# Clearing of the transposed inverse buffers `TT` by the Pool engine at the start of the gated-delta stage

A Trainium2 kernel in raw Bass, reviewed for correctness before it was run.

## The reference

~~~python
import math
import jax, jax.numpy as jnp
from jax import lax
import numpy as np
D_MODEL = 1024
BATCH = 1
SEQ = 1024
DEPTH = 2
D_MIX = D_MODEL
A_WIDTH = D_MIX // 2
A_GROUPS = 8
A_GDIM = A_WIDTH // A_GROUPS
CHUNK = 128
B_HEADS = 8
HEAD_DIM = (D_MIX - A_WIDTH) // B_HEADS
B_WIDTH = B_HEADS * HEAD_DIM
IDX_HEADS = 8
IDX_DIM = HEAD_DIM
TOPK_MAX = 256
Q_BLOCK = 128
ROPE_THETA = 10000.0
LN_EPS = 1e-5
ALPHA = (2.0 * DEPTH) ** 0.25
BETA = (8.0 * DEPTH) ** -0.25
SPLITS = (A_WIDTH, A_WIDTH, A_WIDTH, B_WIDTH, HEAD_DIM, HEAD_DIM, B_WIDTH,
          IDX_HEADS * IDX_DIM, IDX_DIM, IDX_HEADS)
D_IN = sum(SPLITS)
SPLIT_POINTS = tuple(int(p) for p in np.cumsum(SPLITS)[:-1])
def layer_norm(x, g=None, b=None):
    xf = x.astype(jnp.float32)
    mu = jnp.mean(xf, axis=-1, keepdims=True)
    var = jnp.mean(jnp.square(xf - mu), axis=-1, keepdims=True)
    y = (xf - mu) * lax.rsqrt(var + LN_EPS)
    if g is not None:
        y = y * g.astype(jnp.float32) + b.astype(jnp.float32)
    return y.astype(x.dtype)
def rope_tables(positions):
    inv_freq = ROPE_THETA ** (-jnp.arange(0, HEAD_DIM, 2, dtype=jnp.float32) / HEAD_DIM)
    ang = positions.astype(jnp.float32)[..., None] * inv_freq
    return jnp.cos(ang), jnp.sin(ang)
def apply_rope(x, cos, sin):
    x1, x2 = jnp.split(x.astype(jnp.float32), 2, axis=-1)
    return jnp.concatenate([x1 * cos - x2 * sin, x2 * cos + x1 * sin], axis=-1).astype(x.dtype)
def spatial_gating_unit(u, v, g_v, b_v, w_s, b_s):
    bn, s, _ = v.shape
    vn = layer_norm(v, g_v, b_v).reshape(bn, s // CHUNK, CHUNK, A_GROUPS, A_GDIM)
    causal = jnp.tril(jnp.ones((CHUNK, CHUNK), dtype=bool))
    w_m = jnp.where(causal[None], w_s, jnp.zeros_like(w_s))
    mixed = jnp.einsum('gts,bcsgd->bctgd', w_m, vn) + b_s.T[:, :, None]
    return u * mixed.reshape(bn, s, A_WIDTH)
def sparse_attention(q, k, v, q_idx, k_idx, w_idx):
    bn, s, _, _ = q.shape
    top = min(TOPK_MAX, s // 4)
    n_blk = s // Q_BLOCK
    key_pos = jnp.arange(s)
    attn_scale = HEAD_DIM ** -0.5
    w_scaled = w_idx * (IDX_HEADS ** -0.5)
    gather = jax.vmap(lambda tab, idx: tab[idx])
    def block(i):
        start = i * Q_BLOCK
        qb = lax.dynamic_slice_in_dim(q, start, Q_BLOCK, axis=1)
        qib = lax.dynamic_slice_in_dim(q_idx, start, Q_BLOCK, axis=1)
        wb = lax.dynamic_slice_in_dim(w_scaled, start, Q_BLOCK, axis=1)
        qpos = start + jnp.arange(Q_BLOCK)
        causal = key_pos[None, :] <= qpos[:, None]
        logits = jnp.einsum('bthd,bsd->bths', qib, k_idx) * (IDX_DIM ** -0.5)
        score = jnp.einsum('bth,bths->bts', wb, jax.nn.relu(logits)).astype(jnp.float32)
        score = jnp.where(causal[None], score, -jnp.inf)
        _, idx = lax.top_k(score, top)
        valid = idx <= qpos[None, :, None]
        k_sel = gather(k, idx)
        v_sel = gather(v, idx)
        sc = jnp.einsum('bthd,btkd->bthk', qb, k_sel).astype(jnp.float32) * attn_scale
        sc = jnp.where(valid[:, :, None, :], sc, -jnp.inf)
        p = jax.nn.softmax(sc, axis=-1).astype(v.dtype)
        return jnp.einsum('bthk,btkd->bthd', p, v_sel)
    out = lax.map(block, jnp.arange(n_blk))
    return out.transpose(1, 0, 2, 3, 4).reshape(bn, s, B_WIDTH)
def hybrid_layer(x, cond, cos, sin, w_ada, b_ada, w_in, v_norm_g, v_norm_b,
                 w_spatial, b_spatial, w_out, ln_g, ln_b):
    bn, s, _ = x.shape
    mod = cond @ w_ada + b_ada
    shift, scale, gate = jnp.split(mod, 3, axis=-1)
    h = layer_norm(x) * (1.0 + scale[:, None, :]) + shift[:, None, :]
    proj = h @ w_in
    u, v, z_a, q, k, val, z_b, q_idx, k_idx, w_idx = jnp.split(proj, SPLIT_POINTS, axis=-1)
    y_a = jax.nn.silu(z_a) * spatial_gating_unit(u, v, v_norm_g, v_norm_b, w_spatial, b_spatial)
    cq, sq = cos[:, :, None, :], sin[:, :, None, :]
    q = apply_rope(q.reshape(bn, s, B_HEADS, HEAD_DIM), cq, sq)
    k = apply_rope(k, cos, sin)
    q_idx = apply_rope(q_idx.reshape(bn, s, IDX_HEADS, IDX_DIM), cq, sq)
    k_idx = apply_rope(k_idx, cos, sin)
    y_b = jax.nn.silu(z_b) * sparse_attention(q, k, val, q_idx, k_idx, w_idx)
    y = jnp.concatenate([y_a, y_b], axis=-1) @ w_out
    return layer_norm(ALPHA * x + gate[:, None, :] * y, ln_g, ln_b)
def first_inputs(seed: int = 0) -> dict:
    key = jax.random.key(seed)
    ks = jax.random.split(key, 14)
    f32 = jnp.float32
    x = jax.random.normal(ks[0], (BATCH, SEQ, D_MODEL), f32)
    c = jax.random.normal(ks[1], (BATCH, D_MODEL), f32)
    offs = jax.random.randint(ks[2], (BATCH, 1), 0, 1024, dtype=jnp.int32)
    positions = (offs + jnp.arange(SEQ, dtype=jnp.int32)[None, :]).astype(jnp.int32)
    w_ada = 0.5 * D_MODEL ** -0.5 * jax.random.normal(ks[3], (DEPTH, D_MODEL, 3 * D_MODEL), f32)
    gate_one = jnp.concatenate([jnp.zeros((2 * D_MODEL,), f32), jnp.ones((D_MODEL,), f32)])
    b_ada = gate_one[None] + 0.02 * jax.random.normal(ks[4], (DEPTH, 3 * D_MODEL), f32)
    w_in = D_MODEL ** -0.5 * jax.random.normal(ks[5], (DEPTH, D_MODEL, D_IN), f32)
    v_norm_g = 1.0 + 0.02 * jax.random.normal(ks[6], (DEPTH, A_WIDTH), f32)
    v_norm_b = 0.02 * jax.random.normal(ks[7], (DEPTH, A_WIDTH), f32)
    w_spatial = CHUNK ** -0.5 * jax.random.normal(ks[8], (DEPTH, A_GROUPS, CHUNK, CHUNK), f32)
    b_spatial = 1.0 + 0.02 * jax.random.normal(ks[9], (DEPTH, A_GROUPS, CHUNK), f32)
    xavier = math.sqrt(2.0 / (D_MIX + D_MODEL))
    w_out = BETA * xavier * jax.random.normal(ks[10], (DEPTH, D_MIX, D_MODEL), f32)
    ln_g = 1.0 + 0.02 * jax.random.normal(ks[11], (DEPTH, D_MODEL), f32)
    ln_b = 0.02 * jax.random.normal(ks[12], (DEPTH, D_MODEL), f32)
    return {"x": x, "c": c, "positions": positions, "w_ada": w_ada, "b_ada": b_ada,
            "w_in": w_in, "v_norm_g": v_norm_g, "v_norm_b": v_norm_b,
            "w_spatial": w_spatial, "b_spatial": b_spatial, "w_out": w_out,
            "ln_g": ln_g, "ln_b": ln_b}
def first_block(x, c, positions, w_ada, b_ada, w_in, v_norm_g, v_norm_b,
              w_spatial, b_spatial, w_out, ln_g, ln_b):
    cos, sin = rope_tables(positions)
    cond = jax.nn.silu(c)
    for l in range(DEPTH):
        x = hybrid_layer(x, cond, cos, sin, w_ada[l], b_ada[l], w_in[l], v_norm_g[l], v_norm_b[l],
                         w_spatial[l], b_spatial[l], w_out[l], ln_g[l], ln_b[l])
    return x
DEPTH_2 = 1
GRID_W = 64
PLE_DIM = 256
ATT_HEADS = 8
ATT_KV_HEADS = 2
HEAD_DIM_2 = 128
DN_HEADS = 8
DN_DK = 128
DN_DV = 128
CONV_K = 5
CHUNK_2 = 64
EPS = 1e-6
ATT_W = ATT_HEADS * HEAD_DIM_2
KV_W = ATT_KV_HEADS * HEAD_DIM_2
DN_KW = DN_HEADS * DN_DK
DN_VW = DN_HEADS * DN_DV
IN_SIZES = (ATT_W, KV_W, KV_W, ATT_W,
            DN_KW, DN_KW, DN_VW, 2 * DN_HEADS, 2 * DN_HEADS, DN_VW,
            D_MODEL, D_MODEL)
IN_W = ATT_W + 2 * KV_W + ATT_W + 2 * DN_KW + DN_VW + 4 * DN_HEADS + DN_VW + 2 * D_MODEL
def rms_norm(x, w):
    xf = x.astype(jnp.float32)
    y = xf * lax.rsqrt(jnp.mean(xf * xf, axis=-1, keepdims=True) + EPS)
    return (y * w.astype(jnp.float32)).astype(x.dtype)
def l2_norm(x):
    xf = x.astype(jnp.float32)
    return xf * lax.rsqrt(jnp.sum(xf * xf, axis=-1, keepdims=True) + EPS)
def split_cols(t):
    outs, start = [], 0
    for size in IN_SIZES:
        outs.append(t[..., start:start + size])
        start += size
    return outs
def axial_rope_angles(seq_len):
    rows = seq_len // GRID_W
    row = jnp.broadcast_to(jnp.arange(rows)[:, None], (rows, GRID_W)).reshape(seq_len)
    col = jnp.broadcast_to(jnp.arange(GRID_W)[None, :], (rows, GRID_W)).reshape(seq_len)
    n_freq = HEAD_DIM_2 // 4
    inv_freq = ROPE_THETA ** (-jnp.arange(n_freq, dtype=jnp.float32) / n_freq)
    ang = jnp.concatenate([row.astype(jnp.float32)[:, None] * inv_freq,
                           col.astype(jnp.float32)[:, None] * inv_freq], axis=-1)
    return jnp.cos(ang), jnp.sin(ang)
def apply_rope_2(x, cos, sin):
    xf = x.astype(jnp.float32).reshape(*x.shape[:-1], HEAD_DIM_2 // 2, 2)
    x0, x1 = xf[..., 0], xf[..., 1]
    out = jnp.stack([x0 * cos - x1 * sin, x0 * sin + x1 * cos], axis=-1)
    return out.reshape(x.shape).astype(x.dtype)
def gqa_attention(q, k, v):
    B, Hq, S, D = q.shape
    G = Hq // ATT_KV_HEADS
    nb = S // Q_BLOCK
    qb = q.reshape(B, ATT_KV_HEADS, G, nb, Q_BLOCK, D).transpose(3, 0, 1, 2, 4, 5)
    scale = D ** -0.5
    def block(qi):
        s = jnp.einsum('bkgqd,bksd->bkgqs', qi, k).astype(jnp.float32) * scale
        pr = jax.nn.softmax(s, axis=-1).astype(v.dtype)
        return jnp.einsum('bkgqs,bksd->bkgqd', pr, v)
    o = lax.map(block, qb)
    return o.transpose(1, 2, 3, 0, 4, 5).reshape(B, Hq, S, D)
def short_conv(x, w):
    C = x.shape[-1]
    return lax.conv_general_dilated(
        x, w[:, None, :].astype(x.dtype), window_strides=(1,),
        padding=((CONV_K // 2, CONV_K // 2),),
        dimension_numbers=('NWC', 'WIO', 'NWC'), feature_group_count=C)
def chunk_gated_delta_rule(q, k, v, g, beta):
    B, H, S, DK = q.shape
    DV = v.shape[-1]
    n = S // CHUNK_2
    q = q.reshape(B, H, n, CHUNK_2, DK)
    k = k.reshape(B, H, n, CHUNK_2, DK)
    v = v.reshape(B, H, n, CHUNK_2, DV)
    beta = beta.reshape(B, H, n, CHUNK_2)
    g = jnp.cumsum(g.reshape(B, H, n, CHUNK_2), axis=-1)
    tril = jnp.tril(jnp.ones((CHUNK_2, CHUNK_2), dtype=bool))
    eye = jnp.eye(CHUNK_2, dtype=jnp.float32)
    decay = jnp.exp(jnp.where(tril, g[..., :, None] - g[..., None, :], -jnp.inf))
    k_beta = k * beta[..., None]
    v_beta = v * beta[..., None]
    L = jnp.tril(jnp.einsum('bhncd,bhnjd->bhncj', k_beta, k) * decay, -1)
    T = lax.linalg.triangular_solve(eye + L, jnp.broadcast_to(eye, L.shape),
                                    left_side=True, lower=True, unit_diagonal=True)
    u = jnp.einsum('bhncj,bhnjv->bhncv', T, v_beta)
    w = jnp.einsum('bhncj,bhnjd->bhncd', T, k_beta * jnp.exp(g)[..., None])
    a_intra = jnp.einsum('bhncd,bhnjd->bhncj', q, k) * decay
    def step(state, xs):
        q_c, k_c, u_c, w_c, g_c, a_c = xs
        g_last = g_c[..., -1]
        v_new = u_c - jnp.einsum('bhcd,bhdv->bhcv', w_c, state)
        o = (jnp.einsum('bhcd,bhdv->bhcv', q_c * jnp.exp(g_c)[..., None], state)
             + jnp.einsum('bhcj,bhjv->bhcv', a_c, v_new))
        k_dec = k_c * jnp.exp(g_last[..., None] - g_c)[..., None]
        state = state * jnp.exp(g_last)[..., None, None] + jnp.einsum('bhcd,bhcv->bhdv', k_dec, v_new)
        return state, o
    front = lambda t: jnp.moveaxis(t, 2, 0)
    xs = (front(q), front(k), front(u), front(w), front(g), front(a_intra))
    state0 = jnp.zeros((B, H, DK, DV), jnp.float32)
    _, o = lax.scan(step, state0, xs)
    return jnp.moveaxis(o, 0, 2).reshape(B, H, S, DV)
def bidir_gated_deltanet(q, k, v, g, beta):
    flip = lambda t: jnp.flip(t, axis=2)
    o_f = chunk_gated_delta_rule(q, k, v, g[0], beta[0])
    o_b = flip(chunk_gated_delta_rule(flip(q), flip(k), flip(v), flip(g[1]), flip(beta[1])))
    return o_f + o_b
def second_inputs(seed: int = 0) -> dict:
    key = jax.random.key(seed)
    ks = jax.random.split(key, 20)
    nrm = lambda k, shape, scale: jax.random.normal(k, shape, jnp.float32) * scale
    gain = lambda k, shape: 1.0 + 0.02 * jax.random.normal(k, shape, jnp.float32)
    dt = jnp.exp(jax.random.uniform(ks[8], (DEPTH_2, 2, DN_HEADS), jnp.float32,
                                    math.log(1e-3), math.log(1e-1)))
    return {
        'x': nrm(ks[0], (BATCH, SEQ, D_MODEL), 1.0),
        'p': nrm(ks[1], (DEPTH_2, BATCH, SEQ, PLE_DIM), 1.0),
        'norm_pre': gain(ks[2], (DEPTH_2, D_MODEL)),
        'w_in': nrm(ks[3], (DEPTH_2, D_MODEL, IN_W), D_MODEL ** -0.5),
        'q_norm': gain(ks[4], (DEPTH_2, HEAD_DIM_2)),
        'k_norm': gain(ks[5], (DEPTH_2, HEAD_DIM_2)),
        'conv_w': nrm(ks[6], (DEPTH_2, CONV_K, 2 * DN_KW + DN_VW), CONV_K ** -0.5),
        'a_log': jnp.log(jax.random.uniform(ks[7], (DEPTH_2, 2, DN_HEADS), jnp.float32, 1.0, 16.0)),
        'dt_bias': dt + jnp.log(-jnp.expm1(-dt)),
        'dn_norm': gain(ks[9], (DEPTH_2, DN_DV)),
        'w_br_att': nrm(ks[10], (DEPTH_2, ATT_W, D_MODEL), ATT_W ** -0.5),
        'w_br_dn': nrm(ks[11], (DEPTH_2, DN_VW, D_MODEL), DN_VW ** -0.5),
        'w_out': nrm(ks[12], (DEPTH_2, D_MODEL, D_MODEL), D_MODEL ** -0.5),
        'norm_post': gain(ks[13], (DEPTH_2, D_MODEL)),
        'w_ple_proj': nrm(ks[14], (DEPTH_2, PLE_DIM, D_MODEL), PLE_DIM ** -0.5),
        'w_ple_gate': nrm(ks[15], (DEPTH_2, D_MODEL, D_MODEL), D_MODEL ** -0.5),
        'ple_norm': gain(ks[16], (DEPTH_2, D_MODEL)),
    }
def second_block(x, p, norm_pre, w_in, q_norm, k_norm, conv_w, a_log, dt_bias, dn_norm,
              w_br_att, w_br_dn, w_out, norm_post, w_ple_proj, w_ple_gate, ple_norm):
    B, S, _ = x.shape
    cos, sin = axial_rope_angles(S)
    heads = lambda t, nh, hd: t.reshape(B, S, nh, hd).transpose(0, 2, 1, 3)
    for i in range(DEPTH_2):
        h = rms_norm(x, norm_pre[i])
        (aq, ak, av, az, dq, dk, dv, db, da, dz, gate_att, gate_dn) = split_cols(h @ w_in[i])
        q = apply_rope_2(rms_norm(heads(aq, ATT_HEADS, HEAD_DIM_2), q_norm[i]), cos, sin)
        k = apply_rope_2(rms_norm(heads(ak, ATT_KV_HEADS, HEAD_DIM_2), k_norm[i]), cos, sin)
        v = heads(av, ATT_KV_HEADS, HEAD_DIM_2)
        o_att = gqa_attention(q, k, v).transpose(0, 2, 1, 3).reshape(B, S, ATT_W)
        y_att = (o_att * jax.nn.silu(az)) @ w_br_att[i]
        qkv = jax.nn.silu(short_conv(jnp.concatenate([dq, dk, dv], axis=-1), conv_w[i]))
        cq, ck, cv = qkv[..., :DN_KW], qkv[..., DN_KW:2 * DN_KW], qkv[..., 2 * DN_KW:]
        qd = l2_norm(heads(cq, DN_HEADS, DN_DK)) * (DN_DK ** -0.5)
        kd = l2_norm(heads(ck, DN_HEADS, DN_DK))
        vd = heads(cv, DN_HEADS, DN_DV).astype(jnp.float32)
        da4 = da.astype(jnp.float32).reshape(B, S, 2, DN_HEADS)
        db4 = db.astype(jnp.float32).reshape(B, S, 2, DN_HEADS)
        g = -jnp.exp(a_log[i].astype(jnp.float32)) * jax.nn.softplus(da4 + dt_bias[i].astype(jnp.float32))
        beta = jax.nn.sigmoid(db4)
        g = g.transpose(2, 0, 3, 1)
        beta = beta.transpose(2, 0, 3, 1)
        o_dn = bidir_gated_deltanet(qd, kd, vd, g, beta).astype(x.dtype)
        o_dn = rms_norm(o_dn.transpose(0, 2, 1, 3), dn_norm[i]).reshape(B, S, DN_VW)
        y_dn = (o_dn * jax.nn.silu(dz)) @ w_br_dn[i]
        mix = (jax.nn.sigmoid(gate_att) * y_att + jax.nn.sigmoid(gate_dn) * y_dn) @ w_out[i]
        x = x + rms_norm(mix, norm_post[i])
        e = p[i] @ w_ple_proj[i]
        x = x + rms_norm(jax.nn.sigmoid(x @ w_ple_gate[i]) * e, ple_norm[i])
    return x
def setup_inputs(seed=0):
    out = dict(first_inputs(seed))
    for name, value in second_inputs(seed + 1).items():
        if name != "x":
            out[name + "_2"] = value
    return out
def reference(
    x, c, positions, w_ada, b_ada, w_in, v_norm_g, v_norm_b, w_spatial, b_spatial, w_out, ln_g,
    ln_b, p_2, norm_pre_2, w_in_2, q_norm_2, k_norm_2, conv_w_2, a_log_2, dt_bias_2, dn_norm_2,
    w_br_att_2, w_br_dn_2, w_out_2, norm_post_2, w_ple_proj_2, w_ple_gate_2, ple_norm_2,
):
    x = first_block(
        x, c, positions, w_ada, b_ada, w_in, v_norm_g, v_norm_b, w_spatial, b_spatial, w_out,
        ln_g, ln_b,
    )
    return second_block(
        x, p_2, norm_pre_2, w_in_2, q_norm_2, k_norm_2, conv_w_2, a_log_2, dt_bias_2, dn_norm_2,
        w_br_att_2, w_br_dn_2, w_out_2, norm_post_2, w_ple_proj_2, w_ple_gate_2, ple_norm_2,
    )
_drawn_inputs = setup_inputs
def setup_inputs(seed=0):
    import zlib
    import numpy as np
    out = dict(_drawn_inputs(seed))
    spreads = {}
    factors = {'v_norm_g': 8.0,
     'v_norm_b': 8.0,
     'b_spatial': 8.0,
     'norm_pre_2': 2.885,
     'q_norm_2': 8.0,
     'k_norm_2': 8.0,
     'dn_norm_2': 21.26,
     'norm_post_2': 13.985,
     'ple_norm_2': 18.176}
    for name, (base, spread) in spreads.items():
        noise = np.random.default_rng([zlib.crc32(name.encode()), seed]).standard_normal(out[name].shape)
        drawn = base * np.exp(spread * noise) if base else spread * noise
        out[name] = __import__('jax').numpy.asarray(drawn.astype(out[name].dtype))
    for name, factor in factors.items():
        out[name] = (out[name] * factor).astype(out[name].dtype)
    return out
~~~

## The kernel before

This version failed with a data race:

~~~text
RaceCondition: Serialization hazard (Pool instruction with Q7 core 4 writing SBUF partitions 64-79 then Pool instruction with Q7 core 0 writing SBUF partitions 64-79): the earlier instruction is Pool instruction #864 and engine Pool is only synchronized with Pool instructions through #863 when the current instruction issues; two Q7 cores both reading, or both writing, the same 16 SBUF partitions at the same time can corrupt data and hang the Pool engine (seen on trn2 hardware). Make the Pool engine wait for the earlier instruction's completion before it issues the current one.
Earlier instruction:
I-24796 :  PL TensorCopy wait:S[near_mask_808]>=1 out=[dt.float32@dtc_0_set:[[128, 128], [1, 128]]] in=[dt.float32@cst_set+928:[[1072, 128], [0, 8], [1, 16]]]  update:S[Tc_init_782]++1
Current instruction:
I-24797 :  PL Memset out=[dt.float32@dtt0_0_0_set+32768:[[512, 64], [128, 4], [1, 64]]] mode=Const constant=0 
~~~

Parts that the change does not touch are left out, as marked.

~~~python
from contextlib import ExitStack
import numpy as np
import concourse.bass as bass
from concourse import mybir
F32 = mybir.dt.float32
F32R = mybir.dt.float32r
I32 = mybir.dt.int32
U32 = mybir.dt.uint32
ALU = mybir.AluOpType
ACT = mybir.ActivationFunctionType
AX = mybir.AxisListType.X
P = 128
SEQ = 1024
D = 1024
NT = SEQ // P
KC = D // P
HALF = 512
DEPTH = 2
A_W = 512
GROUPS = 8
GD = A_W // GROUPS
HEADS = 8
HD = 64
TOP = min(256, SEQ // 4)
FREE_BLOCKS = TOP // P
LN_EPS = 1e-5
ALPHA = (2.0 * DEPTH) ** 0.25
SPLITS = (A_W, A_W, A_W, HEADS * HD, HD, HD, HEADS * HD, HEADS * HD, HD, HEADS)
OFF = [sum(SPLITS[:n]) for n in range(len(SPLITS) + 1)]
U0, V0, ZA0, Q0, K0, VAL0, ZB0, QI0, KI0, WI0, D_IN = OFF
SMALL = 2 * HD + HD + HEADS
NEG = -1.0e30
SC_OFF = [0]
for _i in range(FREE_BLOCKS, NT):
    SC_OFF.append(SC_OFF[-1] + (_i + 1) * P)
GRID_W = 64
D2 = 128
QH, KVH = 8, 2
DH = 8
CONV = 5
EPS = 1e-6
SIZES = (QH * D2, KVH * D2, KVH * D2, QH * D2, DH * D2, DH * D2, DH * D2, 2 * DH, 2 * DH, DH * D2, D, D)
O2 = [sum(SIZES[:n]) for n in range(len(SIZES) + 1)]
AQ0, AK0, AV0, AZ0, DQ0, DK0, DV0, DB0, DA0, DZ0, GA0, GN0, IN_W = O2
PLE = 256
HG = 4
BLK = 16
C_ID, C_ONE, C_TRIF, C_TRIB, C_CAUS, C_SF, C_SB, C_IF = 0, 128, 256, 384, 512, 640, 768, 896
C_E16 = C_IF + 32
C_B16 = C_E16 + 16
C_W = C_B16 + P
# ... lines 52 to 76 left out
class Core:
    def __init__(self, nc, t, keep):
        self.nc, self.t, self.keep, self.n = nc, t, keep, 0
        self.sems = []
        self.out_stored = [nc.alloc_semaphore(f"out_stored{i}") for i in range(3)]
        self.ps = keep.enter_context(nc.psum_tensor("psum", [P, 8, HALF], F32))
    def sem(self, name):
        self.n += 1
        self.sems.append(self.nc.alloc_semaphore(f"{name}_{self.n}"))
# ... lines 86 to 91 left out
    def sb(self, ctx, name, shape, dt=F32, side="left"):
        self.n += 1
        return ctx.enter_context(self.nc.sbuf_tensor(name, shape, dt, side=side))
# ... lines 95 to 294 left out
def stage_index_inputs(k, l, x_in, h, first):
    nc, t, ps = k.nc, k.t, k.ps
    XB = 2
    with ExitStack() as ctx:
# ... lines 299 to 442 left out
        def _(dve):
# ... lines 444 to 479 left out
            def gather(n, x):
                if x < per_tile:
                    cd.accumulate(dve, per_tile * n + x)
            def hi(n):
                if n:
                    dve.wait_ge(s_hf, n)
                dve.tensor_copy(h.hT[:, 0, :, n * P:(n + 1) * P], hf[n % 2]).then_inc(s_hi, 1)
            for n in range(NT):
# ... lines 488 to 490 left out
                if n:
                    gather(n - 1, 0)
                hi(n)
                if n:
                    gather(n - 1, 1)
# ... lines 496 to 500 left out
def stage_select(k, l, h):
    nc, t, ps = k.nc, k.t, k.ps
    BLOCKS = range(FREE_BLOCKS, NT)
    NB = len(BLOCKS)
    SCORED = NB * HEADS
    CHUNKS = (Q0, V0, ZA0, U0, ZB0)
    OWN = NB - 2
    WIDE = SC_OFF[NB] - SC_OFF[OWN]
    HI_BITS = [float(1 << (16 + i)) for i in range(14, -1, -1)]
    LO_BITS = [float(1 << i) for i in range(15, -1, -1)]
    ROUNDS_AT = {7: 1, 9: 1, 10: 2, 11: 2, 12: 2, 13: 2, 14: 2, 17: 1, 18: 2, 20: 2, 21: 2, 22: 2, 25: 1, 26: 2, 27: 2,
                 28: 2, 29: 2, 30: 1}
    FIRST_ROUND = {j: sum(v for i, v in ROUNDS_AT.items() if i < j) for j in ROUNDS_AT}
    with ExitStack() as ctx:
        ring = h.qs[:, :, :].rearrange("p r (x n) -> p r x n", x=2)
        RING, STAGING, LEAD, TMP = HEADS, 3, 2, 4
        PRE_RING, PRE, PRE_TILES, LAG = 4, KC, NT // 2, 5
        SLICES = len(CHUNKS) * KC
# ... lines 519 to 820 left out
def stage_attend(k, l, h):
    nc, t, ps = k.nc, k.t, k.ps
    N = NT * HEADS
    PM, AHEAD, GH = 5, 4, 4
    TILE = (1, 2, 3, 4, 5, 6, 7, 0)
    VT = NT // 2
    scale = float(HD ** -0.5)
    VALUE_SLOTS = 3
# ... lines 829 to 1214 left out
def stage_first_output(k, l, x_in, x_out, first):
    nc, t, ps = k.nc, k.t, k.ps
    with ExitStack() as ctx:
        w = k.sb(ctx, f"w_out_{l}", [P, 2, KC, D], F32R)
        STAGING = 4
        stg = [k.sb(ctx, f"ostg{i}_{l}", [P, D]) for i in range(STAGING)]
        YF, LEAD, SLOTS = 4, 3, 4
# ... lines 1222 to 1368 left out
def stage_attention_inputs(k, a):
    nc, t, ps = k.nc, k.t, k.ps
    NH = HALF // D2
    CH = 3
    COLS = (AK0, AQ0, AQ0 + HALF)
    THREE = ((0, 0), (0, 1), (1, 0))
    UNITS = [(n, c) for c in range(CH) for n in range(2)] + [(n, c) for n in range(2, NT) for c in range(CH)]
    FIRST = 2 * CH
    SLICES, STAGING = CH * KC, 3
# ... lines 1378 to 1661 left out
def stage_dense_attention(k, a):
    nc, t, ps = k.nc, k.t, k.ps
    N = NT * QH
    G = QH // KVH
    scale = float(D2 ** -0.5)
    THREE = ((0, 0), (0, 1), (1, 0))
# ... lines 1668 to 1840 left out
def stage_branch(k, yT, w_branch, gate_off, silu_off, mix_out, y_in=None, mix_in=None):
# ... lines 1842 to 1844 left out
    GATED = 4
    RING, STAGING, LEAD, TMP, U = 4, 3, 2, 3, 8
    SLICES = len(kinds) * KC
# ... lines 1848 to 2029 left out
def stage_conv(k, hg, hs, d, sc):
    nc, t, ps = k.nc, k.t, k.ps
    C = 3 * HG
    PAD = CONV // 2
    with ExitStack() as ctx:
        decays = hg == 0
        W = 4 * DH
# ... lines 2037 to 2039 left out
        STAGING = 3
# ... lines 2041 to 2475 left out
def stage_delta(k, hg, d, sc):
# ... lines 2477 to 2479 left out
    with ExitStack() as ctx:
# ... lines 2481 to 2485 left out
        NLT = [sc.NLT] + [pair(f"dnlt{i}_", HG, P) for i in range(1, 3)]
        AT = [sc.AT] + [pair(f"dat{i}_", HG, P) for i in range(1, 4)]
        TT = [pair(f"dtt{i}_", HG, P) for i in range(3)]
        W = P // 2
        Td = pair("dtd", HG, W)
        T = pair("dti", HG, W)
        X = pair("dx", HG, W)
# ... lines 2493 to 2496 left out
        S = pair("dstate", HG, D2)
# ... lines 2498 to 2501 left out
        NORMED = range(NT // 2, NT)
# ... lines 2503 to 2522 left out
        TIMES = range(-3, NT + 1)
# ... lines 2524 to 2541 left out
        def high(x, r, s):
            w = BLK << s
            return x.rearrange("p h (b two i) -> p h b two i", two=2, i=w)[:, :, :, 1 - r, :]
        def halves(r):
            lo, hi = slice(0, 64), slice(64, P)
            return (lo, hi) if r == 0 else (hi, lo)
        def gbank(x):
            return ps[:, 2:4, :].rearrange("p b (h x q) -> p (b h) x q", h=HG // 2, x=2)[:, :, x, :]
# ... lines 2550 to 2592 left out
        def _(pe):
# ... lines 2594 to 2627 left out
            def last_left(st):
                for r in range(2):
                    pe.wait_ge(s_half, 2 * st + r + 1)
                for h in range(HG):
                    for r in range(2):
                        lo, hi = halves(r)
                        mm = pe.matmul(lbank(r)[hi, h, :], NLT[st % 3][r][lo, h, hi], T[r][lo, h, :], start=True, stop=True)
                        if h == HG - 1:
                            mm.then_inc(s_Xp, 1)
            def last_right(st):
                for r in range(2):
                    pe.wait_ge(s_X, 3 * 2 * st + 4 + r + 1)
                for h in range(HG):
                    for r in range(2):
                        lo, hi = halves(r)
                        mm = pe.matmul(lbank(r)[lo, h, :], X[r][hi, h, :], TT[st % 3][r][hi, h, hi], start=True, stop=True)
                        if h == HG - 1:
                            mm.then_inc(s_Y, 1)
# ... lines 2646 to 2661 left out
            def solve(st, r):
# ... lines 2663 to 2665 left out
                for h in range(HG):
                    mm = pe.matmul(sbank(r, 0)[:, h, :], TT[st % 3][r][:, h, :], rhs[r][:, h, :], start=True, stop=True)
                mm.then_inc(s_P, 1)
            def into_state(st, r):
# ... lines 2670 to 2712 left out
                    from_state(now - 1, 1)
                if inv:
                    last_left(now)
                if scan:
                    solve(now - 1, 1)
                if inv:
                    last_right(now)
                if scan:
                    into_state(now - 1, 1)
                if ahead(now + 3):
                    gram(now + 3, 0)
                if now - 2 in NORMED:
                    turn_normed(now - 2)
            for r in range(2):
                from_state(NT - 1, r)
            for r in range(2):
                solve(NT - 1, r)
            for r in range(2):
                into_state(NT - 1, r)
            turn_normed(NT - 2)
            turn_normed(NT - 1)
        @block.scalar
        def _(act):
            def decay(st, r):
                make_decay(act, sc, cols(d.cum, st, r), st, r)
            def weigh(st, r):
                act.wait_ge(s_md, 2 * st + r + 1)
                nb = cols(d.nbeta, st, r)
                for h in range(HG):
                    ins = act.activation(gap[r][:, h, :], gap[r][:, h, :], ACT.Copy, scale=nb[:, h:h + 1])
                ins.then_inc(s_nbd, 1)
            def scale_state(st, r):
                u = 2 * st + r
                act.wait_ge(s_QS, u + 1)
                if st:
                    act.wait_ge(s_S, u - 1)
                et = cols(d.et, st, r)
                for h in range(HG):
                    ins = act.activation(S[r][:, h, :], S[r][:, h, :], ACT.Copy, scale=et[:, h:h + 1])
                ins.then_inc(s_Ss, 1)
            def keep_x(st, r, s):
                v = 3 * 2 * st + 2 * s + r
                act.wait_ge(s_Xp, v + 1)
                if v >= 2:
                    act.wait_ge(s_Y, v - 1)
                else:
                    act.wait_ge(s_X0, 1)
                if s == 2:
                    lo, hi = halves(r)
                    act.activation(X[r][hi, :, :], lbank(r)[hi, :, :], ACT.Copy).then_inc(s_X, 1)
                else:
                    act.activation(low(X[r], r, s), low(lbank(r), r, s), ACT.Copy).then_inc(s_X, 1)
            def spread(st, r):
                act.wait_ge(s_mg, 4 * st + r + 1)
                if st >= 3:
                    act.wait_ge(s_P, 2 * (st - 3) + r + 1)
                else:
                    act.wait_ge(s_T0, 1)
                for b in range(2):
                    at = slice(W * b, W * (b + 1))
                    act.activation(TT[st % 3][r][at, :, at], Td[r][at, :, :], ACT.Copy).then_inc(s_spread, 1)
            def merge_half(st, r):
                act.wait_ge(s_mg, 4 * st + 2 + r + 1)
                act.wait_ge(s_spread, 4 * st + 2 * r + 2)
                for b in (0, 64):
                    rows, cs = (slice(b, b + 32), slice(32, 64)) if r == 0 else (slice(b + 32, b + 64), slice(0, 32))
                    ins = act.activation(TT[st % 3][r][rows, :, b + cs.start:b + cs.stop], lbank(r)[rows, :, cs], ACT.Copy)
                ins.then_inc(s_half, 1)
            def merge_last(st, r):
                act.wait_ge(s_Y, 3 * 2 * st + 4 + r + 1)
                lo, hi = halves(r)
                act.activation(TT[st % 3][r][lo, :, hi], lbank(r)[lo, :, :], ACT.Copy).then_inc(s_last, 1)
            def square(st):
                i = st - NORMED[0]
                for r in range(2):
                    act.wait_ge(s_o, 2 * st + r + 1)
                    if i:
                        act.wait_ge(s_sum, 2 * (i - 1) + r + 1)
                    act.activation(sq[r][:, :], d.o[:, tile_of(st, r), :, :].rearrange("p h d -> p (h d)"),
                                   ACT.Square).then_inc(s_sq, 1)
            def keep_normed(st):
                i = st - NORMED[0]
                act.wait_ge(s_wn, 16)
                for r in range(2):
                    act.wait_ge(s_oT, 2 * i + r + 1)
                    if i:
                        act.wait_ge(s_ost[r], 16 * i)
                    act.activation(odT[r][:, :, :], gbank(r), ACT.Copy, scale=wn[:, 0:1]).then_inc(s_ok, 1)
            for now in TIMES[:-1]:
                prep, inv, scan = ahead(now + 3), on(now), on(now - 1)
                if now - 2 in NORMED:
                    square(now - 2)
                if inv:
                    keep_x(now, 0, 0)
                    keep_x(now, 1, 0)
                if scan:
                    scale_state(now - 1, 0)
                if now == 0:
                    weigh(now + 2, 0)
                    weigh(now + 2, 1)
                if prep:
                    decay(now + 3, 0)
                if inv:
                    keep_x(now, 0, 1)
                    keep_x(now, 1, 1)
                    spread(now, 0)
                    spread(now, 1)
                if prep:
                    decay(now + 3, 1)
                    if now != -1:
                        weigh(now + 3, 0)
                if inv:
                    merge_half(now, 0)
                    merge_half(now, 1)
                    keep_x(now, 0, 2)
                    keep_x(now, 1, 2)
                if scan:
                    scale_state(now - 1, 1)
                if inv:
                    merge_last(now, 0)
                    merge_last(now, 1)
                if prep and now != -1:
                    weigh(now + 3, 1)
                if now - 2 in NORMED:
                    keep_normed(now - 2)
            square(NT - 2)
            square(NT - 1)
            keep_normed(NT - 2)
            keep_normed(NT - 1)
        @block.gpsimd
        def _(pool):
            link = chainer(pool, s_pc)
            for r in range(2):
                ins = pool.memset(S[r][:, :, :], 0.0)
            ins.then_inc(s_S0, 1)
            for r in range(2):
                ins = pool.memset(X[r][:, :, :], 0.0)
            ins.then_inc(s_X0, 1)
            pool.tensor_tensor(near[:, :], k.cst[:, C_B16:C_B16 + W], k.cst[:, C_B16 + W:C_B16 + P], ALU.add).then_inc(s_near, 1)
            pool.wait_ge(s_near, 1)
            def set_norm():
                pool.memset(power[:, :, :], -0.5)
                for st in NORMED:
                    for r in range(2):
                        ins = pool.tensor_copy(rq[:, st - NORMED[0], r, :], d.rq[:, :, tile_of(st, r)])
                link(ins)
                link(pool.tensor_tensor(rq2[:, :, :, :], rq[:, :, :, :], rq[:, :, :, :], ALU.mult))
                link(pool.tensor_scalar(rq2[:, :, :, :], rq2[:, :, :, :], 1.0 / D2, None, ALU.mult))
            def norm_factor(st):
                i = st - NORMED[0]
                pool.wait_ge(s_sum, 2 * i + 2)
                if i:
                    pool.wait_ge(s_os, 2 * i)
                link(pool.tensor_tensor(nf[:, :, :], ss[:, :, :], rq2[:, i], ALU.mult))
                link(pool.tensor_scalar(nf[:, :, :], nf[:, :, :], EPS, None, ALU.add))
                link(pool.tensor_tensor(nf[:, :, :], nf[:, :, :], power[:, :, :], ALU.pow))
                pool.tensor_tensor(nf[:, :, :], nf[:, :, :], rq[:, i], ALU.mult).then_inc(s_nf, 1)
            def causal(st, r):
                u = 2 * st + r
                pool.wait_ge(s_dk, u + 1)
                tri = C_TRIF if r == 0 else C_TRIB
                if st:
                    pool.wait_ge(s_AT, u - 1)
                pool.tensor_tensor(md[r][:, :, :], gap[r][:, :, :], bc(k.cst[:, tri:tri + P], 1, HG),
                                   ALU.mult).then_inc(s_md, 1)
            def start_blocks(st):
                if st:
                    pool.wait_ge(s_wide, 2 * st)
                pool.tensor_copy(Tc[:, :, :, :].rearrange("p r h i -> p (r h) i"),
                                 bc(k.cst[:, C_E16:C_E16 + 16], 1, 2 * HG)).then_inc(s_ti, 1)
            def widen(st, r):
                pool.wait_ge(s_solved, st + 1)
                if r == 0 and st:
                    pool.wait_ge(s_half, 2 * (st - 1) + r + 1)
                    pool.wait_ge(s_Y, 3 * 2 * (st - 1) + 2 + r + 1)
                if r == 1 and st:
                    pool.wait_ge(s_Xp, 3 * 2 * (st - 1) + 4 + r + 1)
                dst = Td[0] if r == 0 else T[1]
                pool.tensor_tensor(dst[:, :, :].rearrange("p h (b i) -> p h b i", i=16), bc(Tc[:, r, :, :], 2, W // 16),
                                   bc(near[:, :].rearrange("p (b i) -> p b i", i=16), 1, HG), ALU.mult).then_inc(s_wide, 1)
            def scale_rows(st, r):
                u = 2 * st + r
                pool.wait_ge(s_ec[r], 16 * (st + 1))
                if st:
                    pool.wait_ge(s_QS, u - 1)
                pool.tensor_tensor(kTs[r][:, :, :], d.kT[:, :, tk(st, r)], ecR[r][:, :, :], ALU.mult).then_inc(s_kTs, 1)
                pool.tensor_tensor(qTs[r][:, :, :], d.qT[:, :, tk(st, r)], ecR[r][:, :, :], ALU.mult).then_inc(s_qTs, 1)
                if st == NT - 1:
                    return
                if st:
                    pool.wait_ge(s_KV, u - 1)
                pool.tensor_tensor(kds[r][:, :, :], d.ktok[:, tile_of(st, r), :, :], bc(cols(d.ed, st, r), 2, D2),
                                   ALU.mult).then_inc(s_kds, 1)
            for now in TIMES:
                prep, sub, inv = ahead(now + 3), on(now + 1), on(now)
                if now == TIMES[0]:
                    start_blocks(0)
                if now == TIMES[0]:
                    for i in range(3):
                        for r in range(2):
                            lo, hi = halves(r)
                            ins = pool.memset(TT[i][r][hi, :, lo], 0.0)
                    ins.then_inc(s_T0, 1)
                if now == -1:
                    widen(0, 0)
                    widen(0, 1)
                    start_blocks(1)
                if now - 2 in NORMED:
                    norm_factor(now - 2)
                if inv:
                    scale_rows(now, 0)
                if prep:
                    causal(now + 3, 0)
                    causal(now + 3, 1)
                if sub and now >= 0:
                    widen(now + 1, 0)
                    widen(now + 1, 1)
                    if on(now + 2):
                        start_blocks(now + 2)
                if inv:
                    scale_rows(now, 1)
                if now == 0:
                    set_norm()
            norm_factor(NT - 1)
        @block.vector
        def _(dve):
            link = chainer(dve, s_ch)
            subs = [0]
            def substitute(st, part_of):
                lb = Lb[st % 2]
                for m in part_of:
                    if m == 0:
                        dve.wait_ge(s_ti, st + 1)
                        dve.wait_ge(s_Lb[st % 2], 32 * (st // 2 + 1))
                    w = 15 - m
                    pw = part[:, :, :, 0:w]
                    dve.tensor_tensor(pw, lb[:, :, m, :, m + 1:], bc(Tc[:, :, :, m], 3, w), ALU.mult).then_inc(s_sub, 1)
                    subs[0] += 1
                    dve.wait_ge(s_sub, subs[0])
                    ins = dve.tensor_tensor(Tc[:, :, :, m + 1:], Tc[:, :, :, m + 1:], pw, ALU.add)
                    ins.then_inc(s_sub, 1)
                    subs[0] += 1
                    dve.wait_ge(s_sub, subs[0])
                    if m == 14:
                        dve.engine_nop().then_inc(s_solved, 1)
            def turn_first(st, r):
                u = 2 * st + r
                dve.wait_ge(s_wide, u + 1)
                if r == 0 and st:
                    dve.wait_ge(s_Xp, 3 * 2 * (st - 1) + 4 + r + 1)
                if r == 1 and st:
                    dve.wait_ge(s_half, 2 * (st - 1) + r + 1)
                    dve.wait_ge(s_Y, 3 * 2 * (st - 1) + 2 + r + 1)
                wide, other = (Td[0], T[0]) if r == 0 else (T[1], Td[1])
                dve.transpose(other[:, :, :], wide[:, :, :]).then_inc(s_turn, 1)
            def decayed(st, r):
                u = 2 * st + r
                dve.wait_ge(s_G, u + 1)
                dve.wait_ge(s_nbd, u + 1)
                if st >= 3:
                    dve.wait_ge(s_Xp, 3 * 2 * (st - 3) + 4 + r + 1)
                    if r == 0:
                        dve.wait_ge(s_bk[0], 16 * B16 * (st - 2))
                dve.tensor_tensor(NLT[st % 3][r][:, :, :], gbank(1), gap[r][:, :, :], ALU.mult).then_inc(s_NLT, 1)
                if r:
                    dve.wait_ge(s_NLT, u + 1)
                    if st:
                        dve.wait_ge(s_bk[1], 16 * B16 * st)
                    dve.transpose(NLx[:, :, :], NLT[st % 3][r][:, :, :]).then_inc(s_NLx, 1)
            def attend(st, r):
                u = 2 * st + r
                dve.wait_ge(s_G, u + 1)
                dve.wait_ge(s_md, u + 1)
                if st >= 4:
                    dve.wait_ge(s_AV, 2 * (st - 4) + r + 1)
                dve.tensor_tensor(AT[st % 4][r][:, :, :], gbank(0), md[r][:, :, :], ALU.mult).then_inc(s_AT, 1)
            def merge16(st, r):
                if st == 0 and r == 0:
                    dve.wait_ge(s_m, 16)
                dve.wait_ge(s_Y, 3 * 2 * st + r + 1)
                m = bc(merge[:, r, :].bitcast(U32), 1, HG)
                link(dve.copy_predicated(high(Td[r], r, 0), high(m, r, 0), high(lbank(r), r, 0)))
                dve.transpose(T[r][:, :, :], Td[r][:, :, :]).then_inc(s_mg, 1)
            def merge32(st, r):
                dve.wait_ge(s_Y, 3 * 2 * st + 2 + r + 1)
                if r == 0:
                    dve.transpose(T[0][32:64, :, 0:32], lbank(0)[0:32, :, 32:64]).then_inc(s_mg, 1)
                else:
                    dve.transpose(T[1][64:96, :, 32:64], lbank(1)[96:128, :, 0:32]).then_inc(s_mg, 1)
            def right_side(st, r):
                u = 2 * st + r
                dve.wait_ge(s_KS, u + 1)
                if st:
                    dve.wait_ge(s_P, u - 1)
                dve.tensor_tensor(rhs[r][:, :, :], d.vtok[:, tile_of(st, r), :, :], sbank(r, 0),
                                  ALU.subtract).then_inc(s_rhs, 1)
            def values(st, r):
                u = 2 * st + r
                dve.wait_ge(s_P, u + 1)
                if st:
                    dve.wait_ge(s_KV, u - 1)
                dve.tensor_tensor(new[r][:, :, :], sbank(r, 0), bc(cols(d.beta, st, r), 2, D2), ALU.mult).then_inc(s_new, 1)
            def output(st, r):
                u = 2 * st + r
                n = tile_of(st, r)
                dve.wait_ge(s_AV, u + 1)
                if (n < NT // 2) == (r == 0):
                    dve.tensor_copy(d.o[:, n, :, :], sbank(r, 1)).then_inc(s_o, 1)
                else:
                    dve.wait_ge(s_o, 2 * (NT - 1 - st) + (1 - r) + 1)
                    dve.tensor_tensor(d.o[:, n, :, :], d.o[:, n, :, :], sbank(r, 1), ALU.add).then_inc(s_o, 1)
                if st == NT - 1:
                    return
                dve.wait_ge(s_KV, u + 1)
                dve.wait_ge(s_Ss, u + 1)
                dve.tensor_tensor(S[r][:, :, :], S[r][:, :, :], sbank(r, 0), ALU.add).then_inc(s_S, 1)
            def sum_squares(st):
                i = st - NORMED[0]
                if i:
                    dve.wait_ge(s_nf, i)
                for r in range(2):
                    dve.wait_ge(s_sq, 2 * i + r + 1)
                    dve.tensor_reduce(ss[:, r, :], sq[r][:, :].rearrange("p (h d) -> p h d", h=HG), AX,
                                      ALU.add).then_inc(s_sum, 1)
            def scale_normed(st):
                i = st - NORMED[0]
                dve.wait_ge(s_nf, i + 1)
                for r in range(2):
                    o = d.o[:, tile_of(st, r), :, :]
                    dve.tensor_tensor(o, o, bc(nf[:, r, :], 2, D2), ALU.mult).then_inc(s_os, 1)
            for now in TIMES[:-1]:
                prep, sub, inv, scan = ahead(now + 2), on(now + 1) and now >= 0, on(now), on(now - 1)
                if now == -1:
                    substitute(0, range(0, 9))
                if now - 2 in NORMED:
                    sum_squares(now - 2)
                if prep:
                    decayed(now + 2, 0)
                    attend(now + 2, 0)
                if now == -1:
                    substitute(0, range(9, 15))
                if sub and now:
                    substitute(now + 1, range(0, 2))
                if now == 0:
                    merge16(now, 0)
                    merge16(now, 1)
                if scan:
                    right_side(now - 1, 0)
                if prep:
                    decayed(now + 2, 1)
                    attend(now + 2, 1)
                if inv and now:
                    merge16(now, 0)
                    merge16(now, 1)
                if scan:
                    values(now - 1, 0)
                if sub and now:
                    substitute(now + 1, range(2, 6))
                if inv:
                    merge32(now, 0)
                    merge32(now, 1)
                if now == 0:
                    substitute(now + 1, range(0, 6))
                if now - 2 in NORMED:
                    scale_normed(now - 2)
                if scan:
                    output(now - 1, 0)
                    right_side(now - 1, 1)
                if sub:
                    substitute(now + 1, range(6, 10))
                if scan:
                    values(now - 1, 1)
                if sub:
                    substitute(now + 1, range(10, 15))
                if scan:
                    output(now - 1, 1)
                if on(now + 1):
                    turn_first(now + 1, 0)
                    turn_first(now + 1, 1)
            for r in range(2):
                right_side(NT - 1, r)
            sum_squares(NT - 2)
            for r in range(2):
                values(NT - 1, r)
            for r in range(2):
                output(NT - 1, r)
            scale_normed(NT - 2)
            sum_squares(NT - 1)
            scale_normed(NT - 1)
def stage_mix_out(k, x3, wg):
    nc, t, ps = k.nc, k.t, k.ps
    THREE = ((0, 0), (0, 1), (1, 0))
    LEAD, SLOTS, STAGING, SLICES = 2, 4, 3, 2 * KC
    with ExitStack() as ctx:
        w = k.sb(ctx, "mw", [P, 2, KC, D], F32R)
        ms = [k.sb(ctx, f"mms{i}", [P, 2, KC, P], F32R) for i in range(LEAD)]
        mb = [k.sb(ctx, f"mmb{i}", [P, KC, P]) for i in range(2)]
        stg = [k.sb(ctx, f"mstg{i}", [P, HALF]) for i in range(STAGING)]
        np_ = k.sb(ctx, "mnp", [P, D])
        tmp = k.sb(ctx, "mtmp", [P, D])
        ss = k.sb(ctx, "mss", [P, NT])
        rs = k.sb(ctx, "mrs", [P, NT])
# ... lines 3115 to 3242 left out
def stage_ple(k, x3, wg):
    nc, t, ps = k.nc, k.t, k.ps
    PC = PLE // P
    THREE = ((0, 0), (0, 1), (1, 0))
# ... lines 3247 to 3391 left out
def build(nc, t):
    keep = ExitStack()
    with keep:
        k = Core(nc, t, keep)
        for name, shape in (("cumT", (P, P)), ("ecT", (P, P)), ("blocks", (2, 2, P, HG, BLK))):
            t[name] = nc.dram_tensor(name, shape, F32, kind="Internal").ap()
# ... lines 3398 to 3468 left out
_INS = ["x", "c", "positions", "w_ada", "b_ada", "w_in", "v_norm_g", "v_norm_b", "w_spatial", "b_spatial",
# ... lines 3470 to 3477 left out
def declare(nc, arrays):
    t = {n[3:]: nc.dram_tensor(n, a.shape, mybir.dt.from_np(a.dtype), kind="ExternalInput").ap()
         for n, a in arrays.items()}
    t["out"] = nc.dram_tensor("out_0", (1, SEQ, D), F32, kind="ExternalOutput").ap()
    for n, shape in (("x1", (SEQ, D)), ("x2", (SEQ, D)), ("pj", (4, P, NT, HALF)),
                     ("pj_zbT", (P, 4, SEQ)), ("yTd", (P, KC, SEQ)), ("mixd", (P, KC, SEQ)), ("mixd2", (P, KC, SEQ)), ("hTd", (P, KC, SEQ)), ("od", (P, DH, SEQ))):
        t[n] = nc.dram_tensor(n, shape, F32, kind="Internal").ap()
# ... lines 3485 to 3493 left out
~~~

## The change

The delta stage keeps three rotating pairs of transposed triangular inverses, `TT[i][r]`. The part of each that no later merge writes must be zero before the solve multiplies by it. The change has Pool clear each buffer whole, over all 128 partitions, instead of only the 64 by 64 corner that stays zero. Every Q7 core then writes the same partitions as in the neighbouring Pool instructions, which answers the reported serialization hazard without another wait.

~~~diff
--- before.py
+++ after.py
@@ -2909,10 +2909,9 @@
                     start_blocks(0)
                 if now == TIMES[0]:
                     for i in range(3):
                         for r in range(2):
-                            lo, hi = halves(r)
-                            ins = pool.memset(TT[i][r][hi, :, lo], 0.0)
+                            ins = pool.memset(TT[i][r][:, :, :], 0.0)
                     ins.then_inc(s_T0, 1)
                 if now == -1:
                     widen(0, 0)
                     widen(0, 1)
~~~

## The check

The check is the build for the chip, then a run in the instruction-level simulator with its race detector on. The run must end, and the outputs must be finite and agree with the reference within bounds. The ways it can end:

A. it passes
B. a data race: two accesses to the same memory (SBUF, PSUM or DRAM) that nothing orders, a PSUM bank conflict among them
C. a semaphore race: a wait that different increments can meet, or an increment or clear that is not ordered with a wait and can change what the wait sees
D. deadlock or hang: instructions wait on each other for ever, whether the build finds the cycle, the simulator stops, or the run times out
E. NaN or inf turns up in an output or on the way
F. wrong values: finite, but they differ from the reference by more than the check allows
G. a read of memory that was never written or still holds another tile's data, or an access out of bounds
H. the build refuses the kernel: no space, an operand or instruction that the hardware rules do not allow, or a check of the builder such as low-precision accumulation
I. the chip stops the program with an error

## The review, before the run

**The reported hazard.** The old memset had access pattern `[[512, 64], [128, 4], [1, 64]]` at element offset 32768, which is partition 64. It covered 64 partitions, and the message puts Q7 core 0 on partitions 64-79. The preceding `Tc` copy was full height, with core 4 on those partitions. The new output `TT[i][r][:, :, :]` is `[128, 4, 128]` from partition 0, so core 4 serves 64-79 in both instructions. The GPSIMD Engine Reference page of the Trainium skill gives the same mapping: core k owns partitions 16k to 16k+15 and does its own work in order.

**Other Pool instructions in the stage.** `S`, `X`, `near`, `Tc`, `Td[0]`/`T[1]` in `widen`, `md`, `kTs`, `qTs` and `kds` are all written from partition 0 at full height. `power`, `rq`, `rq2`, `nf` and `ss` are sliced only in free dimensions. No shifted Pool operand remains in the code shown.

**Writers of `TT`, now overlapping the memset.** Only ACT writes it afterwards.
- `spread` writes the two diagonal 64 by 64 blocks. It waits `s_T0 >= 1` for st 0, 1 and 2, which are the first uses of the three slots. The increment sits on the last of six memsets in one Pool stream.
- `merge_half` waits `s_spread >= 4*st + 2*r + 2`. Each `spread` adds 2 and the order is r=0, r=1, so the count is exact.
- `merge_last` waits `s_Y >= 6*st + 4 + r + 1`, which comes after `last_right`. No write to `TT` can precede the clear.

**Readers.** `last_right` reads `TT[hi, h, hi]` after `s_X >= 6*st+4+r+1`. That follows `merge_half` in ACT order, and PE has already waited `s_half`. `solve` reads the whole tensor: both diagonal blocks, the merged `[lo, hi]` corner and the zero `[hi, lo]` corner. All are initialised.

**Reuse of a slot.** `spread(st)` for st >= 3 waits `s_P >= 2*(st-3)+r+1`, so the old solve is finished. It rewrites each diagonal block whole, including the old 32 by 32 merge. `merge_last` rewrites its corner, and nothing touches the zero corner. One clear is enough.

**Packed buffers.** These run later than the point of the earlier failure.
- `widen(st, 0)` rewrites `Td[0]` after `s_half >= 2(st-1)+1` and `s_Y >= 6(st-1)+3`, so `spread` and the second right product are done.
- `widen(st, 1)` rewrites `T[1]` after `s_Xp >= 6(st-1)+6`, which is `last_left` for r=1.
- `turn_first` uses the mirrored waits.
- `X` is rewritten at `s_Y >= v-1`, the right product of the same r one round earlier, including across st.

**Algebra.** For r=0, `last_left` gives NL21 T11 on partitions 64-127. `last_right` gives X^T T22^T on partitions 0-63, and that is the `[lo, hi]` corner of T^T. `merge32` transposes only the 32 by 32 block that `last_left` needs: rows 0:32 for r=0, rows 96:128 for r=1. `merge_half` places both blocks at `b + cs`. The indices agree.

**PSUM.** `merge_half` reads `lbank(r)` after `s_mg >= 4*st+3+r`, so DVE has finished with that r. `last_left` waits both `s_half` counts before writing. With `gbank` on banks 2-3, `lbank` appears to be one bank per r. Even in a shared bank, the last-round reads and writes of one product (left or right) for different r lie on different quadrants.

**Progress.** Walking now = -3 to 0 finds no cycle. `causal(1, 0)` follows the longer memset. `weigh(2, 0)` at now = 0 follows `keep_x(0, ., 0)`, whose operands come from `turn_first` at now = -1. The `s_T0` count is unchanged.

**Space and numerics.** No allocation changes. The extra zeros are overwritten before use.

**Least trusted place.** The hidden PE waits in the first two left and right rounds and in `solve`. They must hold PE until `merge_last` has read `lbank` and written `TT`. The earlier run stopped before reaching them. No visible line contradicts them, and the change does not alter them.

A 0.77, B 0.10, C 0.01, D 0.03, E 0.01, F 0.05, G 0.01, H 0.01, I 0.01

Forecast: A

## The result

The version failed with a data race.

~~~text
PsumBankConflict: PSUM bank conflict (core 0): Activation READ(psum) and the earlier PE WRITE(psum) both use PSUM bank 3, partitions 0-31, and nothing orders them: the earlier instruction is PE instruction #9837 and engine Activation is only synchronized with PE instructions through #9833. Two engines may not access one 2048-byte PSUM bank within the same 32-partition quadrant at the same time, reads included and whether or not their bytes overlap (here partitions 0-127 on PE and 0-127 on Activation): the bank is one single-ported RAM per partition and the hardware does not arbitrate. On trn2 the NEFF runs to completion and NRT reports TRAINIUM_NC_ERROR_TYPE_PSUM_COLLISION (NRT_EXEC_COMPLETED_WITH_ERR, code 1004), a colliding read can return corrupted data and a colliding Activation or DVE write is mostly dropped; measured for every pairing of a PE write, an Activation read or write and a DVE read or write in one block, clean across quadrants and across banks. Order the two with a semaphore wait, or put them on different banks. (neuron-cc's scheduler fences such pairs, in a pass concourse does not run; Tile serializes the accesses to each PSUM bank.)
Prior Instruction I-23937 :  PE Matmult out=[dt.float32@psum_set+1920:[[4096, 128], [1, 128]]] in=[dt.float32@cst_set:[[1072, 128], [1, 128]], dt.float32@d_o_0_set+1920:[[4096, 128], [1, 128]]] start_tensor_calc=True stop_tensor_calc=True is_transpose=True tile_size=(128, 128) tile_position=(0, 0)  update:S[o_turned_775]++1
Current Instruction I-24696 : ACT Activation wait:S[o_turned_775]>=1 out=[dt.float32@dodT0_0_set:[[512, 128], [1, 512]]] in=[dt.float32@psum_set+1024:[[4096, 128], [256, 4], [1, 128]], 0, dt.float32@dwn_0_set:[[1, 128], [1, 1]], 0] func=ActivationFunctionType.Copy  update:S[o_kept_776]++1
~~~

## The repair

A later version passed the same check. Against the failing version:

~~~diff
--- before.py
+++ after.py
@@ -2791,19 +2791,19 @@
                     act.activation(sq[r][:, :], d.o[:, tile_of(st, r), :, :].rearrange("p h d -> p (h d)"),
                                    ACT.Square).then_inc(s_sq, 1)
             def keep_normed(st):
                 i = st - NORMED[0]
                 act.wait_ge(s_wn, 16)
                 for r in range(2):
                     act.wait_ge(s_oT, 2 * i + r + 1)
                     if i:
                         act.wait_ge(s_ost[r], 16 * i)
-                    act.activation(odT[r][:, :, :], gbank(r), ACT.Copy, scale=wn[:, 0:1]).then_inc(s_ok, 1)
+                    act.activation(odT[r][:, :, :], bank(2 + r), ACT.Copy, scale=wn[:, 0:1]).then_inc(s_ok, 1)
             for now in TIMES[:-1]:
                 prep, inv, scan = ahead(now + 3), on(now), on(now - 1)
                 if now - 2 in NORMED:
                     square(now - 2)
                 if inv:
                     keep_x(now, 0, 0)
                     keep_x(now, 1, 0)
                 if scan:
                     scale_state(now - 1, 0)
~~~

## Why

**Where it lies.** The memset change is not the cause. The fault is in `keep_normed`, which the change leaves as it was. The earlier version contained it too but stopped first, at the Pool hazard in this stage's setup. That hazard did not come back.

**The lines.**

- `return ps[:, 2:4, :].rearrange("p b (h x q) -> p (b h) x q", h=HG // 2, x=2)[:, :, x, :]`
- `act.wait_ge(s_oT, 2 * i + r + 1)`
- `act.activation(odT[r][:, :, :], gbank(r), ACT.Copy, scale=wn[:, 0:1]).then_inc(s_ok, 1)`

**The arithmetic.** `ps` has 512 fp32 per bank, so banks 2 and 3 begin at offsets 1024 and 1536. `gbank(0)` covers four runs of 128 that start at 1024, 1280, 1536 and 1792. Two runs lie in each bank. The message prints that operand: `psum_set+1024:[[4096, 128], [256, 4], [1, 128]]`.

The index of `gbank` selects one of two interleaved products. `attend` reads `gbank(0)` and `decayed` reads `gbank(1)` for both directions. `keep_normed` passes the direction `r` instead, so the read for one direction spans both banks.

**The order of events.** For the first normed step, `i` is 0. ACT waits `o_turned >= 1`, writes `dodT0_0` and so is handling r=0. That wait orders ACT after PE #9833. The unordered writer is PE #9837, a transpose from `d_o_0_set+1920`. One tile of `d.o` is 512 elements, so 1920 is tile 3, head 3. For st=4, tile 3 is the r=1 tile if the backward direction runs the tiles in reverse.

The gap of four instructions fits four head transposes for r=1. #9837 writes PSUM offset 1920, in bank 3. By those numbers PE goes straight on to r=1 after r=0, while ACT's r=0 read also takes runs in bank 3. Nothing orders the two, so the checker reports a bank conflict. The bytes need not overlap, and here they do not: 1920 is outside the four runs.

**The repair.** Its only changed line replaces `gbank(r)` by `bank(2 + r)`. If `bank(n)` is PSUM bank n, as its name says, the r=0 read then uses bank 2, and the r=1 read uses bank 3 after `o_turned >= 2`. The existing waits now match the banks. This is a cure, because the memory that the read touches is separated from the write that the wait leaves open. No other line of the repair is involved.

**Wrong values as well.** `turn_normed` is among the lines left out, and offset 1920 is head 3 of r=1 in both layouts. Only the read changed, and the repaired version agreed with the reference. The writer therefore very probably fills one bank per direction.

If so, the failing r=0 read would also have fetched heads 0 and 2 of r=0 and heads 0 and 2 of r=1. That follows from the offsets and was not run to a comparison. Raising the wait to `2 * i + 2` would order this pair, but would leave those heads mixed (not run).

**Not settled.** The definition of `bank`, the body of `turn_normed` and its waits before overwriting banks 2 and 3 are not printed.

## On a chip

It can do harm on a chip: the PSUM page of the Trainium skill reports that a TensorE write and a ScalarE read overlapping on one bank and quadrant raise `PSUM_COLLISION` and mostly corrupt the read. Whether these two would overlap in time on hardware is not run. If the writer keeps one bank per direction, as the repair implies, the read also takes the wrong heads whatever the timing, which rests on the code.

## The review in hindsight

The review forecast A and gave B 0.10. It cleared the memset correctly, and the Pool hazard did not return. The omission shows in its PSUM paragraph, whose quoted sentence is not itself shown false: "With `gbank` on banks 2-3, `lbank` appears to be one bank per r." It noted the two banks and then followed only `lbank`. `keep_normed`, the printed ACT reader of `gbank`, is never traced, although the review itself noted that the earlier run stopped before later code.

The printed lines were enough for the suspicion. `s_oT, 2 * i + r + 1` lets the r=0 read start after one of two increments, while `gbank(0)` has runs in both banks 2 and 3. Transposes for r=1 written as `gbank(1)` or one bank per direction would share a bank with that read, unordered unless a PE wait among the lines left out held them back. A second sign was that `attend` and `decayed` use a fixed index of `gbank` for either direction.

The "least trusted place" went to hidden waits around the left and right rounds, while this fault lay in a printed operand and its wait.

## What to carry to other kernels

When a run stopped at an early checker message, the code behind that point is untested, so a small cure calls for tracing every later PSUM reader as if it were new. For each such read, expand the access pattern into bank numbers and compare them with the banks that the awaited increment covers. A wait for the first half of a pair does not by itself protect a read that spans both halves' banks, even when the bytes are disjoint. An index argument that means a product in one place and a direction in another deserves the same expansion.
